# A change to a kernel

A Trainium2 kernel in Tile. Each change is traced through the code before it is run; then its result is given, and at the end why.

## The inputs

From the reference program:

~~~python
D_MODEL = 2048
BATCH = 1
SEQ = 512
DEPTH = 1
GRID_W = 64
CTX_LEN = 256
M_HEADS = 4
M_V = D_MODEL // 2
M_DV = M_V // M_HEADS
M_QK = M_V // 2
M_DQK = M_QK // M_HEADS
M_CHUNK = 64
R_W = D_MODEL // 2
R_N = 64
R_HEADS = R_W // R_N
R_LORA_W = 64
R_LORA_A = 64
R_LORA_G = 160
D_MIX = M_V + R_W
SPLIT_SIZES = (M_QK, M_QK, M_V, M_V, 4 * M_HEADS, R_W, R_W, R_W, 2 * R_LORA_W, 2 * R_LORA_A, R_LORA_G)
N_IN = 2 * M_QK + 2 * M_V + 4 * M_HEADS + 3 * R_W + 2 * R_LORA_W + 2 * R_LORA_A + R_LORA_G
D_FF = ((8 * D_MODEL // 3 + 255) // 256) * 256
NORM_EPS = 1e-6
GN_EPS = 64e-5
kernel_name = "hybrid_mlstm_rwkv7_prefix_dit_block"
_first_inputs = setup_inputs
_narrow_inputs = setup_inputs
~~~

The reference program's inputs, by name, type and shape:

~~~text
x: float32 [1, 512, 2048]
c: float32 [1, 2048]
ctx: float32 [1, 256, 2048]
c_ctx: float32 [2048]
w_mod: float32 [1, 2048, 12288]
b_mod: float32 [1, 12288]
g_norm1: float32 [1, 2048]
g_norm2: float32 [1, 2048]
w_in: float32 [1, 2048, 6576]
m_conv_w: float32 [1, 3, 1024]
m_conv_b: float32 [1, 1024]
m_gate_b: float32 [1, 4, 4]
m_norm_g: float32 [1, 1024]
r_w0: float32 [1, 2, 1024]
r_w_up: float32 [1, 2, 64, 1024]
r_a0: float32 [1, 2, 1024]
r_a_up: float32 [1, 2, 64, 1024]
r_g_up: float32 [1, 160, 1024]
r_k_k: float32 [1, 1024]
r_k_a: float32 [1, 1024]
r_r_k: float32 [1, 16, 64]
r_gn_w: float32 [1, 1024]
r_gn_b: float32 [1, 1024]
w_out: float32 [1, 2048, 2048]
f_w_up: float32 [1, 2048, 5632]
f_w_gate: float32 [1, 2048, 5632]
f_conv_w: float32 [1, 3, 3, 5632]
f_conv_b: float32 [1, 5632]
f_w_down: float32 [1, 5632, 2048]
g_final: float32 [2048]
~~~

## The kernel

This version passes the check below. Parts that the changes do not touch are left out, as marked.

~~~python
import math
import numpy as np
import concourse.bass as bass
import concourse.tile as tile
from concourse import mybir
F32 = mybir.dt.float32
F32R = mybir.dt.float32r
AF = mybir.ActivationFunctionType
ALU = mybir.AluOpType
PSUM = bass.MemoryType.PSUM
DRAM = bass.MemoryType.DRAM
P = 128
D = 2048
KT = D // P
NX = 512
NC_ = 256
# ... lines 17 to 20 left out
GF = 4
NG = FT // GF
MH = 4
DV = 256
NPAIR = 8
# ... lines 26 to 32 left out
T_MISC, T_LW, T_LA, T_R, T_KR, T_Q, T_K, T_O, T_LG = 0, 1, 2, 3, 11, 19, 23, 27, 35
# ... lines 34 to 42 left out
GCOL = {}
for _h in range(MH):
    GCOL[_h] = _h
    GCOL[32 + _h] = 4 + _h
    GCOL[64 + _h] = 8 + _h
# ... lines 48 to 54 stand in the diff
def body(tc, A, dbg=None):
    nc = tc.nc
    pe, dve, act, pool, sp = nc.tensor, nc.vector, nc.scalar, nc.gpsimd, nc.sync
    dbg = dbg or {}
    cnt = [0]
    def nm(s):
        cnt[0] += 1
        return f"{s}_{cnt[0]}"
    class Pool:
        def __init__(self, name, **kw):
            self.cm = tc.tile_pool(name=name, bufs=1, reuse_waits="tile", **kw)
            self.p = self.cm.__enter__()
        def __call__(self, tag, shape, bufs=1, dt=F32):
            return self.p.tile(list(shape), dt, tag=tag, name=nm(tag), bufs=bufs)
# ... lines 69 to 74 left out
    cst = Pool("cst")
    wp = Pool("wp")
    hp = Pool("hp")
    sm = Pool("sm")
    PB = {"acc": 2, "pre": 2, "ct": 1, "R": 3}
    def PS(tag, shape):
        return ps.tile(list(shape), F32, tag=tag, name=nm(tag), bufs=PB[tag])
    def DT(tag, shape, bufs=1):
        return dr.tile(list(shape), F32, tag=tag, name=nm(tag), bufs=bufs)
    def dump(name, ap):
        if name in dbg:
            sp.dma_start(dbg[name], ap)
    def cload(name, shape):
        t = cst("c_" + name, shape)
        sp.dma_start(t, A[name])
        return t
    rk = Pool("rk")
    rp = Pool("rp")
    cvec = rp("r_up", [P, KT, 2])
    sp.dma_start(cvec, A["cvec"])
    ones = cload("ones", [P, P])
    ctxv = [hp("H", [P, 8, NC_], 8) for _ in range(2)]
    for i in range(2):
        sp.dma_start(ctxv[i], A["ctxT"][:, 8 * i:8 * i + 8, :])
    selg = cload("selg", [P, 2])
    vecs = cload("vecs", [P, NV])
    ident = cload("ident", [P, P])
    bones = cload("bones", [P, P])
# ... lines 103 to 110 stand in the diff
        o = VO[name] + j
        return vecs[:, o:o + n]
    cpad = rp("r_kr", [P, KT, 32])
    pool.memset(cpad, 0.0)
    act.activation(cpad[:, :, 0:2], cvec, AF.Silu)
    csil = cst("csil", [P, KT])
    pool.tensor_copy(csil, cpad[:, :, 0])
    mod = cst("mod", [P, 96])
    modc = cst("modc", [P, 32])
    wm_tags = [("r_Gp", 2), ("r_KR", 1), ("r_BK", 1), ("t_X", 1), ("r_Gp", 2), ("t_Y", 1)]
    wm_i = [0]
    def ada_chunk(j):
        pt = PS("pre", [P, 512])
        def part(k, wm):
            c = k % 4
            pe.matmul(pt[32 * c:32 * c + 32, :], cpad[:, k, :], wm, start=k < 4, stop=k >= 12, tile_position=(0, 32 * c))
        for q in range(0, 8, 4):
            wm = hp("H", [P, 2, 2, 512], 8)
            sp.dma_start(wm, A["wmod"][j, q:q + 2].rearrange("q p g n -> p q g n"))
            for i in range(4):
                part(2 * q + i, wm[:, i // 2, i % 2, :])
            for i in range(2, 4):
                tg, nb = wm_tags[wm_i[0] % len(wm_tags)]
                wm_i[0] += 1
                wm = rp(tg, [P, 2, 512], nb)
                sp.dma_start(wm, A["wmod"][j, q + i])
                for g in range(2):
                    part(2 * (q + i) + g, wm[:, g, :])
        rs = sm("sq", [P, 512], 2)
        act.copy(rs, pt)
        pm = PS("R", [P, 4, 2])
        for i in range(4):
            pe.matmul(pm[:, i, :], rs[:, i * P:(i + 1) * P], selg, start=True, stop=True)
# ... lines 144 to 150 stand in the diff
        acc = sm("adacc", [P, 512], 2)
        for k in range(KT):
            wm = sm("am", [P, 512], 2)
            sp.dma_start(wm, A["wmod"][j, k // 2, :, k % 2, :])
            if k == 0:
                dve.tensor_scalar(acc, wm, csil[:, k:k + 1], None, ALU.mult)
            else:
                dve.scalar_tensor_tensor(acc, wm, csil[:, k:k + 1], acc, ALU.mult, ALU.add)
        late.append((j, acc))
    def ada_finish(j, acc):
        pm = PS("pre", [P, 4])
# ... lines 162 to 167 stand in the diff
        act.activation(dst, dst, AF.Exp, scale=-0.5)
        v = sm("sq", [P, 512], 2)
        dve.tensor_scalar(v[:, :n], src, scale, eps_ap, ALU.mult, ALU.add)
        dve.tensor_tensor(t[:, :n], dst, dst, ALU.mult)
        dve.scalar_tensor_tensor(t[:, :n], t[:, :n], -0.5, v[:, :n], ALU.mult, ALU.mult)
        dve.scalar_tensor_tensor(dst, t[:, :n], 1.5, dst, ALU.add, ALU.mult)
    def small_rsqrt(dst, src, scale, eps_ap, n, w):
        t = sm("srs" + w, [P, 8], 2)
        v = sm("srv" + w, [P, 8], 2)
        dve.tensor_scalar(v[:, :n], src, scale, eps_ap, ALU.mult, ALU.add)
        act.activation(t[:, :n], v[:, :n], AF.Ln)
        act.activation(dst, t[:, :n], AF.Exp, scale=-0.5)
# ... lines 180 to 191 stand in the diff
        act.activation(hi, t, AF.Identity, bias=sh)
        dve.scalar_tensor_tensor(lo, t, sh, hi.bitcast(F32), ALU.add, ALU.subtract)
    def split(t, hi, lo):
        act.copy(hi, t)
        dve.tensor_tensor(lo, t, hi.bitcast(F32), ALU.subtract)
    class HT:
        def __init__(self, n):
            self.n = n
            self.per = 4 * 512 // n
            self.hi, self.lo = [], []
            for _ in range(KT // self.per):
                for l in (self.hi, self.lo):
                    l.append(hp("H", [P, 4, 512], 8, F32R))
# ... lines 205 to 208 left out
        def h(self, k):
            return self._v(self.hi, k)
        def l(self, k):
            return self._v(self.lo, k)
    def modulated(src, rstd, gsc, sh, H, ks=range(KT)):
        for k in ks:
            t = sm("sq", [P, 512], 2)
            dve.scalar_tensor_tensor(t[:, :H.n], src(k), gsc[:, k:k + 1], rstd[:, :H.n], ALU.mult, ALU.mult)
            split_affine(t[:, :H.n], sh[:, k:k + 1], H.h(k), H.l(k))
    def wload(src, shape):
        with tc.high_priority(ahead_[0]):
            raw = wp("wraw", shape, 2)
# ... lines 221 to 227 stand in the diff
        if pt is None:
            pt = PS("acc", [P, 512])
        for half in range(2):
            hi, lo = wload(src[half], [P, 8, P])
            for k8 in range(8):
                k = half * 8 + k8
                pe.matmul(pt[:, :n], hi[:, k8, :], H.h(k), start=k == 0, stop=False)
                pe.matmul(pt[:, :n], hi[:, k8, :], H.l(k), start=False, stop=False)
                pe.matmul(pt[:, :n], lo[:, k8, :], H.h(k), start=False, stop=k == KT - 1)
        return pt
    def proj_cm(t, H):
        return proj(A["wcm"][t], H)
    def proj_tm(t, H, evac):
        ntt = H.n // P
        pts = [PS("acc", [P, 512]) for _ in range(ntt // 2)]
        for q in range(4):
            hi, lo = wload(A["wtm"][t, q], [P, 4, 256])
# ... lines 245 to 253 left out
        for tt in range(ntt):
# ... lines 255 to 269 left out
    rows_d = DT("rows_d", [2, MH, 4, NX])
    mlast = cst("mlast", [64, 2])
    tokb = cst("tokb", [P, 14, 8])
    em = cst("em", [P, 4, 8])
    RW = {0: slice(0, 4), 1: slice(32, 36)}
    def conv1d(pt, j, n, dst):
        act.activation(dst, pt[:, :n], AF.Identity, bias=V("cb", j), scale=V("cw", 8 + j))
        dve.scalar_tensor_tensor(dst[:, 1:n], pt[:, 0:n - 1], V("cw", j), dst[:, 1:n], ALU.mult, ALU.add)
        dve.scalar_tensor_tensor(dst[:, 0:n - 1], pt[:, 1:n], V("cw", 16 + j), dst[:, 0:n - 1], ALU.mult, ALU.add)
    def scan(out, d0, d1, init, op0, op1):
        dve.tensor_tensor_scan(out, d0, d1, init, op0, op1)
    def hslot(*sizes):
        t = hp("H", [P, 2048], 8)
        o = 0
        for z in sizes:
            yield t[:, o:o + z]
# ... lines 286 to 303 stand in the diff
            pe.transpose(pt[:, j, :], s, ident[0:64, 0:64])
        n = len(srcs)
# ... lines 306 to 357 stand in the diff
            act.copy(t[:, :n], pt[:, :n])
        else:
            act.activation(t[:, :n], pt[:, :n], fn)
        act.dma_start(dst, t[:, :n])
    def mlstm_v(h, H, dst):
        proj_tm(4 + h, H, lambda tt, s: keep(s, DV, dst[h, tt]))
    def mlstm_qk(i, H, dst):
# ... lines 365 to 379 stand in the diff
        pool.memset(va[:, :, DV:DV + 1], 1.0)
        sp.dma_start(nmask, A["nmask"])
        Em = {}
# ... lines 383 to 393 stand in the diff
                t0, t1 = (128 * j, NX) if d == 0 else (0, 128 * j + 128)
                ne = t1 - t0
                E = mid[:, 256 * d:256 * d + 256] if ne == 256 else big[:, pos[ne]:pos[ne] + ne]
                do = 128 * j - t0
                dg = E[:, do:do + 128]
                sp.dma_start(dg, rows_d[d, h, j:j + 1, 128 * j:128 * j + 128].to_broadcast([P, 128]))
                dve.scalar_tensor_tensor(dg, dg, tokb[:, 2 + j, dh:dh + 1], nmask[:, d, :], ALU.add, ALU.add)
                act.activation(dg, dg, AF.Exp)
                if t1 - t0 > 128:
                    jj, a0, a1 = (j + 1, 128 * j + 128, NX) if d == 0 else (j - 1, 0, 128 * j)
                    og = E[:, a0 - t0:a1 - t0]
                    sp.dma_start(og, rows_d[d, h, jj:jj + 1, a0:a1].to_broadcast([P, a1 - a0]))
                    act.activation(og, og, AF.Exp, bias=tokb[:, 6 + j, dh:dh + 1])
                Em[(d, 2 + j)] = (E, t0)
        sp.dma_start(qTx, qx_d[h])
        sp.dma_start(kTx[:, NC_:NC_ + NX], kx_d[h])
        sp.dma_start(va[:, :, 0:DV], vx_d[h].rearrange("a p v -> p a v"))
        if h == 0:
# ... lines 412 to 418 stand in the diff
                n = E.shape[-1]
                dve.scalar_tensor_tensor(E, pS[:, t0:t0 + n], QS, E, ALU.mult, ALU.mult)
        ssq = sm("m_ssq", [P, 4], 2)
        for tt in range(4):
# ... lines 423 to 429 stand in the diff
                    pe.matmul(pn, E[:, 128 * tt - t0:128 * tt - t0 + 128], (vc[:, j, :] if j < 2 else va[:, j - 2, :]), start=i == 0, stop=i == len(use) - 1)
                act.activation(dn[:, d:d + 1], pn[:, 256:257], AF.Abs)
# ... lines 432 to 453 stand in the diff
    lw = {}
    la = {}
    Mst = DT("Mst", [NPAIR, 2, P, 64])
    v_d = {"c": DT("v_c", [4, 2, P, 256]), "x": DT("v_x", [4, 4, P, 256])}
    class Unit:
        pass
    def vproj(p, H, seg):
        proj_tm(p, H, lambda tt, s: keep(s, 256, v_d[seg][p, tt]))
    def pair_shared(p, seg):
        n = NX if seg == "x" else NC_
        s = K()
        s.kr = rp("r_kr", [P, NX])
        s.kk = rp("r_kk", [P, NX])
        sp.dma_start(s.kr[:, :n], kr_d[seg][p])
        act.activation(s.kk[:, :n], s.kr[:, :n], AF.Copy, scale=V("rkk", p))
        sq = sm("sq", [P, 512], 2)
        act.activation(sq[:, :n], s.kk[:, :n], AF.Square)
        pn = PS("pre", [P, 512])
        pe.matmul(pn[:, :n], bones, sq[:, :n], start=True, stop=True)
        act.activation(sq[:, :n], pn[:, :n], AF.Ln, bias=BK12)
        act.activation(sq[:, :n], sq[:, :n], AF.Exp, scale=-0.5)
        dve.tensor_tensor(s.kk[:, :n], s.kk[:, :n], sq[:, :n], ALU.mult)
        if seg == "x":
            s.r = rp("r_r", [P, NX])
            sp.dma_start(s.r, r_d[p])
        s.up = rp("r_up", [P, 2, 2, P])
        sp.dma_start(s.up, A["rup"][p])
        return s
    def prep(p, s, seg, d=None):
# ... lines 483 to 495 left out
        for j, (pt, t, vn) in enumerate(((pw, sg, "w0"), (pa, a, "a0"))):
# ... lines 497 to 502 left out
        cum = rp("r_cum", [P, NX])
# ... lines 504 to 508 left out
        for d in dirs:
            rev = slice(None, None, -1) if d else slice(None)
# ... lines 511 to 520 left out
        act.activation(E2, cum, AF.Exp, scale=EH)
# ... lines 522 to 560 left out
        us = []
# ... lines 562 to 567 left out
    def tsolve(units):
        X = rp("t_X", [64, 32, 32], 1)
        Y = rp("t_Y", [64, 32, 32], 1)
        so = DT("ts_o", [2, 64, 32, 32], 4)
        off = [0, 32]
        def blocks(u, b):
            bs = slice(32 * b, 32 * b + 32)
            for g in range(u.nch // 4):
                q = u.p0 + b * u.q + 8 * g
                yield slice(q, q + 8), u.G_d[u.c0 // 4 + g, bs, :, :, bs].rearrange("s c h t -> (c h) s t")
        for u in units:
            u.q, u.p0, u.so = 2 * u.nch, off[u.d], so
            off[u.d] += 2 * u.q
            for b in range(2):
                for ps_, g in blocks(u, b):
                    sp.dma_start((X if u.d == 0 else Y)[ps_], g)
        assert off == [32, 64]
        dve.tensor_copy(X[32:64], Y[32:64].rearrange("p s t -> p t s"))
        T1 = rp("t_T", [64, 256], 1)
        x = X
        dve.memset(x.rearrange("p s t -> p (s t)")[:, 0:1024:33], 1.0)
        for t in range(30, 0, -1):
            m = 31 - t
            w = T1[:, 0:t * m].rearrange("p (s t) -> p s t", t=m)
            dve.tensor_tensor(w, x[:, 0:t, t:t + 1].to_broadcast([64, t, m]), x[:, t:t + 1, t + 1:32].to_broadcast([64, t, m]), ALU.mult)
            dve.tensor_tensor(x[:, 0:t, t + 1:32], x[:, 0:t, t + 1:32], w, ALU.add)
        act.copy(Y, x.rearrange("p s t -> p t s"))
        sp.dma_start(so[0], X)
        sp.dma_start(so[1], Y)
        for u in units:
            for b in range(2):
                for ps_, g in blocks(u, b):
                    sp.dma_start(g, (X if u.d == 0 else Y)[ps_])
    def chain_load(u, tt):
# ... lines 602 to 610 left out
        sp.dma_start(o.UV[64:128], v_d[u.seg][u.p // 2, tt, :, po:po + 128].rearrange("(b t) v -> t b v", b=2))
        fwd = u.d == 0
        fa, fb = (slice(0, 32), slice(32, 64)) if fwd else (slice(32, 64), slice(0, 32))
        XT = rk("t_XT", [64, 4, 32], 2)
        q = u.p0 + (0 if fwd else u.q) + 4 * tt
        sp.dma_start(XT[fa], u.so[1 if fwd else 0, q:q + 4].rearrange("a s t -> s a t"))
        pw = PS("ct", [64, 256])
# ... lines 618 to 620 left out
        ws = XT.rearrange("s a t -> s (a t)")
        act.copy(ws[fb], pw[fb, 0:128])
        for i in range(4):
            pe.matmul(px[fa, 32 * i:32 * i + 32], ws[fb, 32 * i:32 * i + 32], o.G[fb, i // 2, i % 2, fb], start=True, stop=True)
# ... lines 625 to 637 stand in the diff
        ci = c % 2
        UV = o.UV[:, ci, :]
        bank = PS("R", [P, 4, P])
        pR, pU, pM = (bank[:, i, :] for i in range(3))
        pU = pU[0:64]
        H2 = [slice(64 * h, 64 * h + 64) for h in range(2)]
        pe.matmul(pR[0:kc], o.KB[:, ci, 0:kc], u.M, start=True, stop=False, skip_group_check=True)
        for h, hs in enumerate(H2):
            pe.matmul(pR[0:64, hs], o.G[64:128, ci, h, 0:64], UV[64:128, hs], start=False, stop=True, skip_group_check=True)
        Rs = rk("r_Rs", [64, P], 2)
        act.copy(Rs, pR[0:64])
        for h, hs in enumerate(H2):
            pe.matmul(pU[:, hs], o.G[0:64, ci, h, 0:64], Rs[:, hs], start=False, stop=True, skip_group_check=True)
        act.copy(UV[0:64], pU)
        if not (x and last):
            pe.matmul(pM, o.KB[:, ci, kc:kc + 128], UV, start=not x, stop=True, skip_group_check=True)
# ... lines 654 to 671 stand in the diff
                ops.append((tt, chain_load(u, tt)))
# ... lines 673 to 679 stand in the diff
        dve.tensor_tensor(kd, kd, s.r, ALU.mult)
        rk2 = rk("r_rk2", [P, 2], 2)
        pool.tensor_scalar(rk2, bones2, V("rrk", p), None, ALU.mult)
        pb = PS("pre", [P, 4, 2])
        for tt in range(4):
            pe.matmul(pb[:, tt, :], kd[:, 128 * tt:128 * tt + 128], rk2, start=True, stop=True)
        bo = rk("r_bo", [P, 8], 6)
        act.copy(bo, pb.rearrange("p a b -> p (a b)"))
# ... lines 688 to 702 stand in the diff
        small_rsqrt(rs, mu, 1.0 / 64, BGN, 8, "r")
        dve.tensor_tensor(g4(y), g4(y), b8(rs), ALU.mult)
# ... lines 705 to 711 stand in the diff
        gs = sq.rearrange("p a b -> p (a b)")
        sp.dma_start(gs, g_d[p])
        pt = PS("ct", [P, 512])
        for tt in range(4):
            pe.transpose(pt[:, 128 * tt:128 * tt + 128], y[:, tt, :], ident)
        dve.scalar_tensor_tensor(gs, pt, V("gnb", p), gs, ALU.add, ALU.mult)
        sp.dma_start(yT[p], gs)
        dump(f"y{p}", gs)
    def half_cm(t, H, half, pt):
        hi, lo = wload(A["wcm"][t][half], [P, 8, P])
        for k8 in range(8):
            k = half * 8 + k8
            f = dict(stop=k8 == 7, skip_group_check=True)
            pe.matmul(pt, hi[:, k8, :], H.h(k), start=k8 == 0, **f)
            pe.matmul(pt, hi[:, k8, :], H.l(k), start=False, **f)
            pe.matmul(pt, lo[:, k8, :], H.h(k), start=False, **f)
    def half_tm(t, H, half, pt):
        for q in range(2 * half, 2 * half + 2):
            hi, lo = wload(A["wtm"][t, q], [P, 4, 256])
            for k4 in range(4):
                k = q * 4 + k4
                for tt in range(2):
                    o = pt[:, tt * 256:tt * 256 + 256]
                    xs = slice(tt * P, tt * P + P)
                    f = dict(stop=k % 8 == 7, skip_group_check=True)
                    pe.matmul(o, H.h(k)[:, xs], hi[:, k4, :], start=k % 8 == 0 and tt == 0, **f)
                    pe.matmul(o, H.l(k)[:, xs], hi[:, k4, :], start=False, **f)
                    pe.matmul(o, H.h(k)[:, xs], lo[:, k4, :], start=False, **f)
    ctx_plan = [("r_G", 6, ("cm", T_LW, T_LA))]
# ... lines 741 to 751 stand in the diff
                act.copy(d, pt)
            else:
                for i, t in enumerate(ts):
                    pt = PS("acc", [P, 512])
                    half_cm(t, H, 0, pt[:, 0:NC_])
                    act.copy(d[:, i * NC_:i * NC_ + NC_], pt[:, 0:NC_])
            part.append(d)
        return part
    def ctx_finish(H, part):
        for d, (_, _, (kind, *ts)) in zip(part, ctx_plan):
            if kind == "tm":
                pt = PS("acc", [P, 512])
                half_tm(ts[0], H, 1, pt)
                t = ev()
# ... lines 766 to 771 stand in the diff
                half_cm(T, H, 1, pt)
                t = ev()
                dve.tensor_tensor(t[:, 0:NC_], pt, d[:, i * NC_:i * NC_ + NC_], ALU.add)
                if T in (T_LW, T_LA):
                    q, tag, f = (lw, "w", AF.Tanh) if T == T_LW else (la, "a", AF.Copy)
                    q["c"] = rk("r_l" + tag, [P, NX], 1)[:, 0:NC_]
                    act.activation(q["c"], t[:, 0:NC_], f)
                elif T >= T_K:
                    conv1d(t[:, 0:NC_], 4 + T - T_K, NC_, t[:, NC_:2 * NC_])
# ... lines 781 to 787 stand in the diff
        ks = slice(8 * half, 8 * half + 8)
        for j in range(2 * half, 2 * half + 2):
            ada_chunk(j)
            ada_chunk(4 + j)
        for i, t in enumerate((mod, modc)):
            dve.scalar_tensor_tensor(gsc[:, ks, i], t[:, 16 + 8 * half:24 + 8 * half], 1.0, V("g1", 8 * half, 8), ALU.add, ALU.mult)
        if half == 0:
            Hc = HT(NC_)
# ... lines 796 to 810 stand in the diff
        pm = proj_cm(T_MISC, Hx)
        lg = [sm("am", [P, NX], 2) for _ in range(2)]
        act.activation(lg[1], pm, AF.Sigmoid)
        keep(pm, NX, mi_d["x"])
        act.activation(lg[0], proj_cm(T_LG, Hx), AF.Sigmoid)
        for p in range(NPAIR):
            gu = ev()[:, 0:2 * P].rearrange("p (a b) -> p a b", b=P)
            sp.dma_start(gu, A["rgup"][p])
            pg = PS("acc", [P, 512])
# ... lines 820 to 826 left out
        keep(proj_cm(T_R + p, Hx), NX, r_d[p])
    def x_head(h):
        mlstm_qk(h, Hx, qx_d)
        mlstm_qk(4 + h, Hx, kx_d)
# ... lines 831 to 871 stand in the diff
            x_pair(p + 1)
        if p == 0:
            for i, (t, q) in enumerate((("w", lw), ("a", la))):
                q["x"] = rk("r_l" + t, [P, NX], 1)
# ... lines 876 to 889 stand in the diff
    Hm = HT(NX)
    def mix(k):
        t = ev()
        sp.dma_start(t, hmT[k] if k < 8 else yT[k - 8])
        split(t, Hm.h(k), Hm.l(k))
    def out_half(m, half):
        pt = PS("acc", [P, 512])
        hi, lo = wload(A["wout"][m][half], [P, 8, P])
        for k8 in range(8):
            k = half * 8 + k8
            pe.matmul(pt, hi[:, k8, :], Hm.h(k), start=k8 == 0, stop=False)
            pe.matmul(pt, hi[:, k8, :], Hm.l(k), start=False, stop=False)
            pe.matmul(pt, lo[:, k8, :], Hm.h(k), start=False, stop=k8 == 7)
        return pt
    for k in range(8):
        mix(k)
    for m in range(KT):
        t = xload(m)
# ... lines 908 to 914 stand in the diff
    rk.close()
    gsc2 = cst("gsc2", [P, KT])
    dve.scalar_tensor_tensor(gsc2, mod[:, 64:80], 1.0, V("g2", 0, 16), ALU.add, ALU.mult)
    fp = Pool("fp")
    x1 = fp("x1", [P, KT, NX])
    for m in range(KT):
        sp.dma_start(x1[:, m, :], x1_d[m])
# ... lines 922 to 928 stand in the diff
    sp.dma_start(fvec, A["fvec"])
    up = [fp(f"upad{i}", [P, GH + 2, GW + 2]) for i in range(2)]
    for t in up:
        pool.memset(t, 0.0)
    def ff_tile(f):
        pu = proj(A["wup"][f], H2)
        u = up[f % 2]
        act.copy(u[:, 1:GH + 1, 1:GW + 1], pu.rearrange("p (a b) -> p a b", b=GW))
        pg = proj(A["wgate"][f], H2)
        cv = fp("f_cv", [P, GH, GW], 2)
        dve.tensor_scalar(cv, u[:, 0:GH, 0:GW], fvec[:, f, 0:1], fvec[:, f, 9:10], ALU.mult, ALU.add)
        for tap in range(1, 9):
            a, b = divmod(tap, 3)
            dve.scalar_tensor_tensor(cv, u[:, a:a + GH, b:b + GW], fvec[:, f, tap:tap + 1], cv, ALU.mult, ALU.add)
# ... lines 943 to 955 left out
    for g in range(NG):
        for f in range((g + 1) * GF, min((g + 1) * GF + ahead, FT)):
            ff[f] = ff_tile(f)
        for m2 in range(0, KT, 2):
            hi, lo = wload(A["wdn"][g, m2 // 2], [P, 2, GF, P])
            for m in range(2):
                pt = PS("acc", [P, 512])
                for k in range(GF):
                    th, tl = ff[g * GF + k]
                    pe.matmul(pt, hi[:, m, k, :], th, start=k == 0, stop=False)
                    pe.matmul(pt, hi[:, m, k, :], tl, start=False, stop=False)
                    pe.matmul(pt, lo[:, m, k, :], th, start=False, stop=k == GF - 1)
                xm = x1[:, m2 + m, :]
# ... lines 969 to 975 stand in the diff
        sp.dma_start(A["out"][m], t)
    for q in (fp, sm, hp, wp, cst):
        q.close()
    ps_cm.__exit__(None, None, None)
    dr_cm.__exit__(None, None, None)
def pack(I):
    f = np.float32
    c_ = np.ascontiguousarray
    tr = lambda w: c_(w.T.reshape(KT, P, -1).transpose(1, 0, 2))
    ch = lambda v: v.reshape(-1, P).T
    o = {}
    o["xT"] = tr(I["x"][0])
    o["ctxT"] = tr(I["ctx"][0])
    o["cvec"] = c_(np.stack([I["c"][0], I["c_ctx"]]).reshape(2, KT, P).transpose(2, 1, 0))
# ... lines 990 to 1056 left out
    rs = np.ones((P, NX + 1), f)
# ... lines 1058 to 1060 left out
def kernel(**inputs):
# ... lines 1062 to 1066 left out
    A = {k[3:]: nc.dram_tensor(k, v.shape, mybir.dt.from_np(v.dtype), kind="ExternalInput").ap() for k, v in arrays.items()}
    A["out"] = nc.dram_tensor("out_0", (KT, P, NX), F32, kind="ExternalOutput").ap()
# ... lines 1069 to 1073 left out
~~~

## The check

Each version is built for the chip and then run in the instruction-level simulator with its race detector on. The run must end, and the outputs must be finite and agree with the reference within bounds. A version can fail by a data race, a semaphore race, a deadlock, NaN or inf, wrong values, a read of memory that it has not written, or a refusal by the build. The simulator fills memory that was never written with NaN and refuses most reads of bytes that still belong to an earlier tile. Tile gives a tile its slot at its first write; tiles of one tag take their slots in the order in which the code first writes them, while other ready work may be reordered; a deadlock over slots is found when the kernel is built. The race detector takes semaphore waits and drains, with what follows from them, as order. Queue order serves between TensorE's matmuls and transposes, except in the row-tile case below; on another engine it does not order a compute instruction's write after an earlier compute instruction's read, whatever the distance. It also counts as data races, when nothing orders them, two engines on one PSUM bank and 32-partition quadrant, reads included; two matmuls from different row tiles of one tiling mode into one bank and quadrant; and two Pool instructions in which different Q7 cores both read or both write the same 16 partitions, the cores being counted from each operand's start partition. A wait on an engine's compute instruction covers its earlier compute instructions. Most reads of SBUF or PSUM bytes last written under another tensor's name are refused, padding included.

## Change 1, to the kernel above

~~~diff
--- before.py
+++ after.py
@@ -48,7 +48,10 @@
     GCOL[96 + _h] = 12 + _h
 LGCOL = [c for c in range(P) if c not in GCOL][:32]
 AHEAD = 3000
-AHEAD_X = 0
+AHEAD_X = 3000
+NEARLY = 2
+SPLIT_X = 1
+CTX_AT = (2, 4)
 TCOPT = dict(schedule_with_timeline_sim=True)
 class K:
     pass
@@ -103,8 +106,8 @@
     gmask = cload("gmask", [P, 2, P])
     reset = cload("reset", [P, NX + 1])
     bones2 = cload("bones2", [P, 2])
-    bconst = cst("bconst", [P, 4])
-    for j, v in enumerate((1.0, 1e-6, 1e-12, 64e-5)):
+    bconst = cst("bconst", [P, 5])
+    for j, v in enumerate((1.0, 1e-6, 1e-12, 64e-5, 0.0)):
         pool.memset(bconst[:, j:j + 1], v)
     B1, BN, BK12, BGN = (bconst[:, j:j + 1] for j in range(4))
     def V(name, j=0, n=1):
@@ -144,7 +147,7 @@
         for i, t in enumerate((mod, modc)):
             dve.tensor_tensor(t[:, 4 * j:4 * j + 4], pm[:, :, i], V("bmod", 4 * j, 4), ALU.add)
     late = []
-    ahead_ = [AHEAD]
+    ahead_ = [AHEAD, 1]
     def ada_late(j):
         while len(late) >= 2:
             ada_finish(*late.pop(0))
@@ -162,6 +165,8 @@
         for i in range(4):
             pe.matmul(pm[:, i:i + 1], acc[:, i * P:(i + 1) * P], ones[:, 0:1], start=True, stop=True)
         dve.tensor_tensor(mod[:, 4 * j:4 * j + 4], pm, V("bmod", 4 * j, 4), ALU.add)
+    def ev():
+        return sm("ev", [P, 512], 3)
     def rsqrt_big(dst, src, scale, eps_ap, n):
         t = sm("ev", [P, 512], 3)
         act.activation(dst, src, AF.Ln, bias=eps_ap, scale=scale)
@@ -180,12 +185,23 @@
         dve.tensor_tensor(t[:, :n], dst, dst, ALU.mult)
         dve.scalar_tensor_tensor(t[:, :n], t[:, :n], -0.5, v[:, :n], ALU.mult, ALU.mult)
         dve.scalar_tensor_tensor(dst, t[:, :n], 1.5, dst, ALU.add, ALU.mult)
-    def rstd_of(r, load, n):
+    def rstd_of(r, load, n, acc=False):
         pt = PS("pre", [P, 512])
-        for k in range(KT):
-            sq = sm("sq", [P, 512], 2)
-            act.activation(sq[:, :n], load(k), AF.Square)
-            pe.matmul(pt[:, :n], ones, sq[:, :n], start=k == 0, stop=k == KT - 1)
+        if acc:
+            su = ev()
+            for k in range(KT):
+                if k == 0:
+                    act.activation(su[:, :n], load(k), AF.Square)
+                    continue
+                sq = sm("sq", [P, 512], 2)
+                act.activation(sq[:, :n], load(k), AF.Square)
+                dve.tensor_tensor(su[:, :n], su[:, :n], sq[:, :n], ALU.add)
+            pe.matmul(pt[:, :n], ones, su[:, :n], start=True, stop=True)
+        else:
+            for k in range(KT):
+                sq = sm("sq", [P, 512], 2)
+                act.activation(sq[:, :n], load(k), AF.Square)
+                pe.matmul(pt[:, :n], ones, sq[:, :n], start=k == 0, stop=k == KT - 1)
         rsqrt_big(r[:, :n], pt[:, :n], 1.0 / D, BN, n)
         return r
     def split_affine(t, sh, hi, lo):
@@ -221,7 +237,9 @@
             sp.dma_start(raw, src)
             hi = wp("whi", shape, 2, F32R)
             lo = wp("wlo", shape, 2, F32R)
-            split(raw, hi, lo)
+            n = shape[1] // ahead_[1]
+            for i in range(0, shape[1], n):
+                split(raw[:, i:i + n], hi[:, i:i + n], lo[:, i:i + n])
         return hi, lo
     def proj(src, H, pt=None):
         n = H.n
@@ -286,18 +304,23 @@
             o += z
         assert o <= 2048
     def gates(seg, n):
-        mi, t, lf, z4 = hslot(NX, NX, NX, NX)
-        lf, z4 = lf[0:64], z4[0:64]
+        mi, T = (rk("r_y", [P, NX], 2) for _ in range(2))
+        lf, b = (sm("adacc", [P, NX], 2)[0:64] for _ in range(2))
+        t, mm = T[64:128], T[0:64]
         sp.dma_start(mi[:, :n], mi_d[seg])
         act.activation(mi[:, :n], mi[:, :n], AF.Identity, bias=V("gb"))
-        act.activation(t[64:128, :n], mi[64:128, :n], AF.Abs)
-        act.activation(t[64:128, :n], t[64:128, :n], AF.Exp, scale=-1.0)
-        act.activation(t[64:128, :n], t[64:128, :n], AF.Ln, bias=B1[64:128])
-        dve.scalar_tensor_tensor(lf[:, :n], mi[64:128, :n], 0.0, t[64:128, :n], ALU.min, ALU.subtract)
-        b1, b2, mm, ext = (a[0:64] for a in hslot(NX, NX, NX, NC_ + 1))
-        for a in (z4, mm, b1, b2):
-            pool.memset(a, 0.0)
-        return mi, lf, z4, b1, b2, mm, ext
+        act.activation(t[:, :n], mi[64:128, :n], AF.Abs)
+        act.activation(t[:, :n], t[:, :n], AF.Exp, scale=-1.0)
+        act.activation(t[:, :n], t[:, :n], AF.Ln, bias=B1[64:128])
+        dve.scalar_tensor_tensor(lf[:, :n], mi[64:128, :n], 0.0, t[:, :n], ALU.min, ALU.subtract)
+        pool.memset(mm, 0.0)
+        pool.memset(b, 0.0)
+        return mi[0:64], lf, b, mm
+    def after_key(d, dst, lf, mi):
+        rev = slice(None) if d else slice(None, None, -1)
+        scan(dst[:, rev], bconst[RW[d], 4:5].to_broadcast(list(dst.shape)), lf[:, rev], 0.0, ALU.add, ALU.add)
+        dve.tensor_tensor(dst, dst, lf, ALU.subtract)
+        dve.tensor_tensor(dst, dst, mi, ALU.add)
     def to_tok(cols, srcs):
         pt = PS("pre", [P, 8, 64])
         for j, s in enumerate(srcs):
@@ -306,52 +329,37 @@
         for d in range(2):
             act.copy(tokb[:, cols:cols + n, 4 * d:4 * d + 4], pt[:, 0:n, 32 * d:32 * d + 4])
     def gates_ctx():
-        mi, lf, z4, b3, _, mm, ext = gates("c", NC_)
+        mi, lf, b3, mm = gates("c", NC_)
         for d in range(2):
             r = RW[d]
             rev = slice(None, None, -1) if d else slice(None)
-            irev = slice(None) if d else slice(None, None, -1)
             m = mm[r, 0:NC_]
             scan(m[:, rev], lf[r, 0:NC_][:, rev], mi[r, 0:NC_][:, rev], 0.0, ALU.add, ALU.max)
             e = NC_ - 1 if d == 0 else 0
             dve.tensor_copy(mlast[r, 0:1], m[:, e:e + 1])
-            x = ext[r, 0:NC_ + 1]
-            dve.memset(x[:, NC_:NC_ + 1] if d == 0 else x[:, 0:1], 0.0)
-            o = x[:, 0:NC_] if d == 0 else x[:, 1:NC_ + 1]
-            scan(o[:, irev], z4[r, 0:NC_], lf[r, 0:NC_][:, irev], 0.0, ALU.add, ALU.add)
-            ex = x[:, 1:NC_ + 1] if d == 0 else x[:, 0:NC_]
-            dve.tensor_tensor(b3[r, 0:NC_], mi[r, 0:NC_], ex, ALU.add)
+            after_key(d, b3[r, 0:NC_], lf[r, 0:NC_], mi[r, 0:NC_])
         to_tok(0, [b3[:, 0:128], b3[:, 128:256]])
     def gates_x():
-        mi, lf, z4, b1, b2, mm, ext = gates("x", NX)
-        cum = list(hslot(NX, NX, NX, NX))
+        mi, lf, b2, mm = gates("x", NX)
         for d in range(2):
             r = RW[d]
             rev = slice(None, None, -1) if d else slice(None)
-            irev = slice(None) if d else slice(None, None, -1)
             m = mm[r]
             scan(m[:, rev], lf[r][:, rev], mi[r][:, rev], mlast[r, 0:1], ALU.add, ALU.max)
             for j in range(4):
                 bs = slice(128 * j, 128 * j + 128)
                 ts_ = slice(128 * j, NX) if d == 0 else slice(0, 128 * j + 128)
-                cj = cum[j][r]
+                cj = sm("am", [P, NX], 2)[r]
                 o, a = cj[:, ts_], lf[r, ts_]
                 n = o.shape[-1]
-                scan(o[:, rev], z4[r, 0:n], a[:, rev], 0.0, ALU.add, ALU.add)
-                dve.tensor_tensor(b1[r, bs], mi[r, bs], cj[:, bs], ALU.subtract)
+                scan(o[:, rev], bconst[r, 4:5].to_broadcast([4, n]), a[:, rev], 0.0, ALU.add, ALU.add)
+                after_key(d, b2[r, bs], lf[r, bs], mi[r, bs])
+                dve.tensor_tensor(mi[r, bs], mi[r, bs], cj[:, bs], ALU.subtract)
                 dve.tensor_tensor(o, o, m[:, ts_], ALU.subtract)
-                x = ext[r, 0:129]
-                dve.memset(x[:, 128:129] if d == 0 else x[:, 0:1], 0.0)
-                q = x[:, 0:128] if d == 0 else x[:, 1:129]
-                scan(q[:, irev], z4[r, 0:128], lf[r, bs][:, irev], 0.0, ALU.add, ALU.add)
-                ex = x[:, 1:129] if d == 0 else x[:, 0:128]
-                dve.tensor_tensor(b2[r, bs], mi[r, bs], ex, ALU.add)
                 sp.dma_start(rows_d[d, :, j, ts_], o)
-        to_tok(2, [q[:, 128 * j:128 * j + 128] for q in (b1, b2) for j in range(4)])
+        to_tok(2, [q[:, 128 * j:128 * j + 128] for q in (mi, b2) for j in range(4)])
         to_tok(10, [mm[:, 128 * j:128 * j + 128] for j in range(4)])
         act.activation(em, tokb[:, 10:14, :], AF.Exp, scale=-1.0)
-    def ev():
-        return sm("ev", [P, 512], 3)
     def keep(pt, n, dst, fn=None):
         t = ev()
         if fn is None:
@@ -365,15 +373,29 @@
         t = ev()
         conv1d(proj_cm(T_Q + i, H), i, H.n, t[:, :H.n])
         sp.dma_start(dst[i % 4], t[:, :H.n])
-    def mlstm_head(h):
-        qTx, kTx, vc = hslot(NX, NC_ + NX, 2 * 257)
-        va, mid, nmask = hslot(4 * 257, NX, 2 * P)
-        hn, *sos = hslot(4 * DV, NX, NX)
-        bigs = list(hslot(1024, 1024))
-        Es = list(hslot(NX, NX, NX, NX))
-        vc, va = (t.rearrange("p (a v) -> p a v", v=257) for t in (vc, va))
-        hn = hn.rearrange("p (a v) -> p a v", v=DV)
-        nmask = nmask.rearrange("p (a v) -> p a v", v=P)
+    def mlstm_head(h, early):
+        if early:
+            nps = "pre"
+            qTx, mid = rp("r_kr", [P, NX]), rp("r_kk", [P, NX])
+            kt = rp("r_KR", [P, 1024])
+            kTx, t = kt[:, 0:NC_ + NX], kt[:, NC_ + NX:]
+            hns = [rp("r_kd", [P, 2, DV], 2) for _ in range(2)]
+            va, vc = rp("r_Gp", [P, 4, 257], 2), rp("r_E1", [P, 2, 257])
+            nmask = rp("r_up", [P, 2, P])
+            bigs = [rp("r_BK", [P, 1024]), rp("r_Gp", [P, 1024], 2)]
+            Es = [rp(g, [P, NX]) for g in ("r_sg", "r_a", "r_cum", "r_t1")]
+        else:
+            nps = "acc"
+            qk, mid, t = hslot(2 * NX + NC_, NX, DV)
+            qTx, kTx = qk[:, 0:NX], qk[:, NX:]
+            hn = qk[:, 0:4 * DV].rearrange("p (a v) -> p a v", v=DV)
+            hns = [hn[:, 0:2], hn[:, 2:4]]
+            va, vc, nmask = hslot(4 * 257, 2 * 257, 2 * P)
+            vc, va = (a.rearrange("p (a v) -> p a v", v=257) for a in (vc, va))
+            nmask = nmask.rearrange("p (a v) -> p a v", v=P)
+            bigs = list(hslot(1024, 1024))
+            Es = list(hslot(NX, NX, NX, NX))
+        hn = [a[:, i] for a in hns for i in range(2)]
         sp.dma_start(kTx[:, 0:NC_], kc_d[h])
         sp.dma_start(vc[:, :, 0:DV], vc_d[h].rearrange("a p v -> p a v"))
         pool.memset(vc[:, :, DV:DV + 1], 1.0)
@@ -383,11 +405,11 @@
         for d in range(2):
             dh = 4 * d + h
             base = 0 if d == 0 else 3
-            for c in range(2):
-                E = Es[2 * d + c]
-                sp.dma_start(E, rows_d[d, h, base:base + 1, :].to_broadcast([P, NX]))
-                act.activation(E, E, AF.Exp, bias=tokb[:, c, dh:dh + 1])
-                Em[(d, c)] = (E, 0)
+            E = Es[2 * d]
+            sp.dma_start(E, rows_d[d, h, base:base + 1, :].to_broadcast([P, NX]))
+            for c in (1, 0):
+                act.activation(Es[2 * d + c], E, AF.Exp, bias=tokb[:, c, dh:dh + 1])
+                Em[(d, c)] = (Es[2 * d + c], 0)
             big = bigs[d]
             pos = {512: 0, 384: 512, 128: 896}
             for j in range(4):
@@ -412,7 +434,7 @@
             dump("q0", qTx)
             dump("k0", kTx[:, NC_:])
         for j in range(6):
-            pS = PS("acc", [P, 512])
+            pS = PS("pre", [P, 512])
             pe.matmul(pS, kTx[:, 128 * j:128 * j + 128], qTx, start=True, stop=True)
             for d in range(2):
                 E, t0 = Em[(d, j)]
@@ -423,7 +445,7 @@
             nums = []
             dn = sm("m_dn", [P, 2], 2)
             for d in range(2):
-                pn = PS("acc", [P, 257])
+                pn = PS(nps, [P, 257])
                 use = [0, 1] + [2 + j for j in range(4) if (j <= tt if d == 0 else j >= tt)]
                 for i, j in enumerate(use):
                     E, t0 = Em[(d, j)]
@@ -432,22 +454,19 @@
                 nums.append(pn)
             dve.tensor_tensor(dn, dn, em[:, tt, h::4], ALU.max)
             dve.reciprocal(dn, dn)
-            t = ev()[:, 0:DV]
             act.activation(t, nums[0][:, 0:DV], AF.Copy, scale=dn[:, 0:1])
-            dve.scalar_tensor_tensor(hn[:, tt, :], nums[1][:, 0:DV], dn[:, 1:2], t, ALU.mult, ALU.add)
-            act.activation(t, hn[:, tt, :], AF.Square, accum_out=ssq[:, tt:tt + 1])
-        if h == 0:
-            dump("hmraw0", hn)
+            dve.scalar_tensor_tensor(hn[tt], nums[1][:, 0:DV], dn[:, 1:2], t, ALU.mult, ALU.add)
+            act.activation(t, hn[tt], AF.Square, accum_out=ssq[:, tt:tt + 1])
         rs = sm("m_rs", [P, 4], 2)
         small_rsqrt(rs, ssq, 1.0 / DV, BN, 4, "m")
         for tt in range(4):
-            dve.tensor_scalar(hn[:, tt, :], hn[:, tt, :], rs[:, tt:tt + 1], None, ALU.mult)
+            dve.tensor_scalar(hn[tt], hn[tt], rs[:, tt:tt + 1], None, ALU.mult)
         for half in range(2):
-            so = sos[half]
+            so = rp("r_r", [P, NX]) if early else ev()
             sp.dma_start(so, so_d[2 * h + half])
-            pt = PS("acc", [P, 512])
+            pt = PS(nps, [P, 512])
             for tt in range(4):
-                pe.transpose(pt[:, 128 * tt:128 * tt + 128], hn[:, tt, 128 * half:128 * half + 128], ident)
+                pe.transpose(pt[:, 128 * tt:128 * tt + 128], hn[tt][:, 128 * half:128 * half + 128], ident)
             dve.scalar_tensor_tensor(so, pt, V("mng", 2 * h + half), so, ALU.mult, ALU.mult)
             sp.dma_start(hmT[2 * h + half], so)
             dump(f"hm{2 * h + half}", so)
@@ -625,13 +644,13 @@
         dve.tensor_copy(o.G[fa, :, :, fb], px[fa].rearrange("p (c h t) -> p c h t", h=2, t=32))
         return o
     def chain_init(u):
-        u.M = rk(f"r_M{u.d}", [P, P], 2)
+        u.M = rk(f"r_M{u.d}", [P, P], 4)
         pool.memset(u.M, 0.0)
         if u.seg == "x":
             for h in range(2):
                 hs = slice(64 * h, 64 * h + 64)
                 sp.dma_start(u.M[hs, hs], Mst[u.p, u.d, hs, :])
-            u.y = rk(f"r_y{u.d}", [P, 4, 128], 2)
+            u.y_d = DT("yr_d", [4, P, 128], 16)
     def chain_step(u, o, c, last):
         x = u.seg == "x"
         kc = 128 if x else 64
@@ -654,18 +673,20 @@
         if x:
             for h, hs in enumerate(H2):
                 pe.matmul(pR[64:128, hs], o.G[:, ci, h, 64:128], UV[:, hs], start=False, stop=True, skip_group_check=True)
-            act.copy(u.y[64 * (c % 2):64 * (c % 2) + 64, c // 2, :], pR[64:128])
+            act.copy(o.y[64 * ci:64 * ci + 64], pR[64:128])
             if last:
                 return
         for hs in H2:
             dve.scalar_tensor_tensor(u.M[hs, hs], u.M[hs, hs], u.gC[hs, u.c0 + c:u.c0 + c + 1], pM[hs, hs], ALU.mult, ALU.add)
             if last:
                 sp.dma_start(Mst[u.p, u.d, hs, :], u.M[hs, hs])
-    def chain(us):
+    def chain(us, mid):
         for u in us:
             chain_init(u)
         n = us[0].nch // 2
         for i in range(n):
+            if i == n // 2:
+                mid()
             ops = []
             for u in us:
                 tt = i if u.d == 0 else n - 1 - i
@@ -673,7 +694,12 @@
             for j in range(2):
                 for u, (tt, o) in zip(us, ops):
                     c = 2 * tt + (j if u.d == 0 else 1 - j)
+                    if u.seg == "x" and j == 0:
+                        o.y = rk("r_yt", [P, 128], 4)
                     chain_step(u, o, c, i == n - 1 and j == 1)
+            for u, (tt, o) in zip(us, ops):
+                if u.seg == "x":
+                    sp.dma_start(u.y_d[tt], o.y)
     def bonus(p, uf, ub, s):
         kd = uf.kd
         dve.tensor_tensor(kd, kd, ub.kd, ALU.add)
@@ -688,15 +714,16 @@
         return bo
     def finalize_pair(p, uf, ub, bo):
         po = (p % 2) * 128
-        y = uf.y
+        y, sq = (rk("r_y", [P, 4, 128], 2) for _ in range(2))
+        for t, u in ((y, uf), (sq, ub)):
+            sp.dma_start(t, u.y_d.rearrange("a p v -> p a v"))
         g4 = lambda t: t.rearrange("p a (h c) -> p (a h) c", h=2)
         b8 = lambda t: t[:, :, None].to_broadcast([P, 8, 64])
-        dve.tensor_tensor(y, y, ub.y, ALU.add)
+        dve.tensor_tensor(y, y, sq, ALU.add)
         mu = rk("r_mu", [P, 8], 2)
         dve.tensor_reduce(mu, g4(y), mybir.AxisListType.X, ALU.add)
         dve.tensor_scalar(mu, mu, 1.0 / 64, None, ALU.mult)
         dve.tensor_tensor(g4(y), g4(y), b8(mu), ALU.subtract)
-        sq = ub.y
         act.activation(sq, y, AF.Square)
         dve.tensor_reduce(mu, g4(sq), mybir.AxisListType.X, ALU.add)
         rs = rk("r_rs", [P, 8], 1)
@@ -705,7 +732,7 @@
         gw = rk("r_gw", [P, P], 1)
         sp.dma_start(gw, A["gnw"][:, 128 * p:128 * p + 128].to_broadcast([P, P]))
         dve.tensor_tensor(y, y, gw[:, None, :].to_broadcast([P, 4, P]), ALU.mult)
-        vt = ub.y
+        vt = sq
         sp.dma_start(vt, v_d["x"][p // 2, :, :, po:po + 128].rearrange("a p v -> p a v"))
         dve.tensor_tensor(g4(vt), g4(vt), b8(bo), ALU.mult)
         dve.tensor_tensor(y, y, vt, ALU.add)
@@ -741,11 +768,11 @@
     for p in range(0, NPAIR, 2):
         ctx_plan += [(("r_KB", "r_G")[p // 2 % 2], 6, ("tm", p // 2)), (("r_KB", "r_G")[p // 2 % 2], 6, ("cm", T_KR + p, T_KR + p + 1))]
     ctx_plan += [("r_G", 6, ("cm", T_MISC)), ("r_KB", 6, ("cm", T_K, T_K + 1)), ("r_KB", 6, ("cm", T_K + 2, T_K + 3))]
-    ctx_plan += [(f"r_y{h % 2}", 2, ("tm", 4 + h)) for h in range(MH)]
+    ctx_plan += [(("r_y", "am")[h // 2], 2, ("tm", 4 + h)) for h in range(MH)]
     def ctx_half(H):
         part = []
         for tag, bufs, (kind, *ts) in ctx_plan:
-            d = rk(tag, [P, 512], bufs)
+            d = (sm if tag == "am" else rk)(tag, [P, 512], bufs)
             if kind == "tm":
                 pt = PS("acc", [P, 512])
                 half_tm(ts[0], H, 0, pt)
@@ -766,6 +793,7 @@
                 dve.tensor_tensor(t, pt, d, ALU.add)
                 dst = v_d["c"][ts[0]] if ts[0] < 4 else vc_d[ts[0] - 4]
                 sp.dma_start(dst.rearrange("a p v -> p a v"), t.rearrange("p (a v) -> p a v", v=256))
+                yield
                 continue
             for i, T in enumerate(ts):
                 pt = PS("acc", [P, 512])[:, 0:NC_]
@@ -781,7 +809,12 @@
                     sp.dma_start(kc_d[T - T_K], t[:, NC_:2 * NC_])
                 else:
                     sp.dma_start(mi_d["c"] if T == T_MISC else kr_d["c"][T - T_KR], t[:, 0:NC_])
+            yield
     rc = rstd_of(rp("r_r", [P, 512]), lambda k: ctxv[k // 8][:, k % 8, :], NC_)
+    def xload(k):
+        t = ev()
+        sp.dma_start(t, A["xT"][:, k, :])
+        return t
     gsc = cst("gsc", [P, KT, 2])
     Hc = None
     for half in range(2):
@@ -796,15 +829,47 @@
         modulated(lambda k: ctxv[k // 8][:, k % 8, :], rc, gsc[:, :, 1], modc[:, 0:16], Hc, range(8 * half, 8 * half + 8))
         if half == 0:
             part = ctx_half(Hc)
-    ctx_finish(Hc, part)
-    def xload(k):
-        t = ev()
-        sp.dma_start(t, A["xT"][:, k, :])
-        return t
-    rx = rstd_of(sm("adacc", [P, 512], 2), xload, NX)
+            rx = rstd_of(sm("adacc", [P, 512], 2), xload, NX, True)
+    solve_q, chain_q = [], []
+    fin_q = []
+    def do_finalize():
+        while fin_q:
+            p, us, bo = fin_q.pop(0)
+            finalize_pair(p, us[0], us[1], bo)
+    def do_chain(n=1):
+        if len(chain_q) >= n:
+            job = [t for _ in range(n) for t in chain_q.pop(0)]
+            chain([u for _, us, _ in job for u in us], do_finalize)
+            fin_q.extend(t for t in job if t[2] is not None)
+    def do_solve():
+        if solve_q:
+            job = solve_q.pop(0)
+            tsolve([u for _, us, _ in job for u in us])
+            chain_q.append(job)
+    def ctx_job(p):
+        do_chain()
+        job = []
+        for pp in range(p, p + 2):
+            s = pair_shared(pp, "c")
+            job.append((pp, prep(pp, s, "c"), None))
+        do_solve()
+        solve_q.append(job)
+    def x_job(p):
+        if p < 2:
+            do_chain()
+        else:
+            do_chain(2)
+        s = pair_shared(p, "x")
+        us = prep(p, s, "x", 0) + prep(p, s, "x", 1)
+        job = [(p, us, bonus(p, us[0], us[1], s))]
+        do_solve()
+        solve_q.append(job)
+    for i, _ in enumerate(ctx_finish(Hc, part)):
+        if i in CTX_AT:
+            ctx_job(2 * CTX_AT.index(i))
+    ahead_[:] = AHEAD_X, SPLIT_X
     Hx = HT(NX)
     modulated(xload, rx, gsc[:, :, 0], mod[:, 0:16], Hx)
-    ahead_[0] = AHEAD_X
     def x_first():
         for i, (T, f) in enumerate(((T_LW, AF.Tanh), (T_LA, None))):
             keep(proj_cm(T, Hx), NX, l_d[i], f)
@@ -831,41 +896,13 @@
         mlstm_v(h, Hx, vx_d)
         for i in range(2 * h, 2 * h + 2):
             keep(proj_cm(T_O + i, Hx), NX, so_d[i], AF.Sigmoid)
-    solve_q, chain_q = [], []
-    def do_chain(n=1):
-        if len(chain_q) >= n:
-            job = [t for _ in range(n) for t in chain_q.pop(0)]
-            chain([u for _, us, _ in job for u in us])
-            for p, us, bo in job:
-                if bo is not None:
-                    finalize_pair(p, us[0], us[1], bo)
-    def do_solve():
-        if solve_q:
-            job = solve_q.pop(0)
-            tsolve([u for _, us, _ in job for u in us])
-            chain_q.append(job)
-    def ctx_job(p):
-        do_chain()
-        job = []
-        for pp in range(p, p + 2):
-            s = pair_shared(pp, "c")
-            job.append((pp, prep(pp, s, "c"), None))
-        do_solve()
-        solve_q.append(job)
-    def x_job(p):
-        if p < 2:
-            do_chain()
-        else:
-            do_chain(2)
-        s = pair_shared(p, "x")
-        us = prep(p, s, "x", 0) + prep(p, s, "x", 1)
-        job = [(p, us, bonus(p, us[0], us[1], s))]
-        do_solve()
-        solve_q.append(job)
     x_first()
-    for p in range(0, NPAIR, 2):
+    for p in range(2 * len(CTX_AT), NPAIR, 2):
         ctx_job(p)
-        ada_late(8 + p // 2)
+    gates_ctx()
+    gates_x()
+    for j in range(4):
+        ada_late(8 + j)
     x_pair(0)
     for p in range(NPAIR):
         if p + 1 < NPAIR:
@@ -876,14 +913,15 @@
                 sp.dma_start(q["x"], l_d[i])
         x_job(p)
         ada_late(12 + p)
+    do_solve()
     for h in range(MH):
         x_head(h)
-    do_solve()
-    do_chain(2)
-    gates_ctx()
-    gates_x()
-    for h in range(MH):
-        mlstm_head(h)
+        if h == NEARLY - 1:
+            do_chain(2)
+            for i in range(NEARLY):
+                mlstm_head(i, True)
+    for h in range(NEARLY, MH):
+        mlstm_head(h, False)
     assert not chain_q and not solve_q
     while late:
         ada_finish(*late.pop(0))
@@ -908,7 +946,7 @@
         pt = out_half(m, 0)
         dve.scalar_tensor_tensor(t, pt, mod[:, 32 + m:33 + m], t, ALU.mult, ALU.add)
         sp.dma_start(x1_d[m], t)
-    ahead_[0] = AHEAD
+    ahead_[:] = AHEAD, 1
     for k in range(8, 16):
         mix(k)
     rp.close()
@@ -922,7 +960,7 @@
         pt = out_half(m, 1)
         dve.scalar_tensor_tensor(x1[:, m, :], pt, mod[:, 32 + m:33 + m], x1[:, m, :], ALU.mult, ALU.add)
     dump("x1", x1)
-    r2 = rstd_of(ev(), lambda k: x1[:, k, :], NX)
+    r2 = rstd_of(sm("adacc", [P, 512], 2), lambda k: x1[:, k, :], NX, True)
     H2 = HT(NX)
     modulated(lambda k: x1[:, k, :], r2, gsc2, mod[:, 48:64], H2)
     fvec = fp("fvec", [P, FT, 10])
@@ -969,7 +1007,7 @@
                 dve.scalar_tensor_tensor(xm, pt, mod[:, 80 + m2 + m:81 + m2 + m], xm, ALU.mult, ALU.add)
         for f in range((g + 1) * GF + ahead, min((g + 2) * GF, FT)):
             ff[f] = ff_tile(f)
-    r3 = rstd_of(ev(), lambda k: x1[:, k, :], NX)
+    r3 = rstd_of(sm("adacc", [P, 512], 2), lambda k: x1[:, k, :], NX, True)
     for m in range(KT):
         t = fp("xt", [P, NX], 2)
         dve.scalar_tensor_tensor(t, x1[:, m, :], V("gf", m), r3, ALU.mult, ALU.mult)
~~~

### Trace

1. The diff, in order.
   - Constants: `AHEAD_X` becomes 3000; `NEARLY = 2`, `SPLIT_X = 1`, `CTX_AT = (2, 4)` are new.
   - `bconst` gains column 4, value 0.0. `ahead_` becomes a two-element list. `ev` moves up.
   - `rstd_of` gains `acc`: sums of squares go into an `ev` tile, with one matmul into `pre`.
   - `wload` splits in a loop over pieces, here one piece.
   - `gates`, `gates_ctx`, `gates_x`: `H` slots give way to `r_y`, `adacc`, `am`; new `after_key`.
   - `mlstm_head(h, early)`: `rp` tags when early, four `H` slots otherwise; PSUM `pre` or `acc`; `hn` is a list; `E` is loaded once per direction.
   - `chain_init`, `chain_step`, `chain`: `r_M` has 4 slots, y goes through `r_yt` to DRAM `y_d` (16 slots), and `mid` is a callback.
   - `finalize_pair` loads y from DRAM into two `r_y` tiles.
   - `ctx_plan` uses `r_y` and `am`; `ctx_finish` is a generator.
   - Queues: new `fin_q` and `do_finalize`; ctx jobs run inside `ctx_finish`; gates run early; two heads run after `x_head(1)`.
   - `r2` and `r3` sit in `adacc`.

2. `rstd_of` with `acc`. `ev` has 3 slots and `xload` also takes `ev`. Can `su` starve the loads? At k=0 the argument `load(0)` runs first, so first writes come as t0, su, t1, t2. `su` holds one slot until `pe.matmul(pt[:, :n], ones, su[:, :n], start=True, stop=True)`, and the loads alternate through the other two. Slots come from those that are free, so the loop advances. `rsqrt_big` takes its `ev` tile after that matmul. `rx` keeps one of two `adacc` slots until `modulated(xload, rx, ...)`; the next `adacc` users are the gates, after that read. For `r2` and `r3`, `late` has been emptied.

3. `bconst`: columns 0 to 4 are all memset by the five-value loop. In `after_key`, the inputs `bconst[RW[d], 4:5]` and `lf` both start at partition 0 (d=0) or 32 (d=1), so they share a quadrant. For d=0 the reversed scan forms the inclusive suffix sum of `lf`; subtracting `lf` makes it exclusive; adding `mi` gives the old `ex + mi`. For d=1 the forward scan does the same for the prefix. In `gates_x`, `after_key` reads `mi[r, bs]` before `dve.tensor_tensor(mi[r, bs], mi[r, bs], cj[:, bs], ALU.subtract)` replaces it. Values agree.

4. Gate tiles: `T[64:128]` is written by the Abs activation, `T[0:64]` by memset. `scalar_tensor_tensor` reads `mi[64:128]` and `t`, both starting at 64. `to_tok` reads all 64 rows of `mi`, written by the load and the Identity activation; `b` and `mm` were memset. `mi_d["x"]` is written in `x_first` and `mi_d["c"]` in `ctx_finish`, both earlier. No unwritten row remains.

5. `ctx_plan` slots. `r_G` holds items 0, 3, 4, 7, 8, 9 (six); `r_KB` holds 1, 2, 5, 6, 10, 11 (six); `r_y` holds 12 and 13; `am` holds 14 and 15. Does a ctx job inside `ctx_finish` need `r_G` or `r_KB`? Part of `prep` and of `chain_load` is left out. At i=2, `ctx_job(0)` finds both queues empty. At i=4, `ctx_job(2)` finds `chain_q` still empty, preps, then solves job 0. No `chain_load` runs before the generator ends. Its data are ready: item 0 gives `lw`, `la`; items 1 and 2 give v 0 and kr 0, 1; items 3 and 4 give v 1 and kr 2, 3. No cycle is visible.

6. `mlstm_head` early. `t` is `kt[:, 768:]`, 256 wide, equal to `DV`. `va` and `bigs[1]` take the two `r_Gp` slots. `mid` is 512 wide, and `256*d:256*d+256` fits. `pre` has 2 slots: a head needs two `pn` at once, and `pS` is finished by then. `[P, 257]` F32 is 1028 bytes, within a 2 KiB bank. The loop `for c in (1, 0)` reads `E` into its sibling first and overwrites `E` last. No operand fault.

7. `mlstm_head` late. `qk` 1280 + 512 + 256 = 2048; the second slot is 1028 + 514 + 256 = 1798. `hn` overlays `qTx` and part of `kTx`, written only after the six `pS` matmuls have been coded; both are views of one tile, so the dependency is tracked. The four slots fit in eight.

8. Chain output. Each x step group takes one `r_yt` per unit, four units, four slots. `act.copy(o.y[64 * ci:64 * ci + 64], pR[64:128])` covers both halves after j=0 and j=1, then `u.y_d[tt]` is stored. Each of the four trips stores one tt, so `y_d` is fully written. The `r_y` and `r_yt` bytes replace 8192 bytes of `r_y0`/`r_y1`: 4096 + 2048 + 2048 for the added `r_M` slots gives 8192, so growth there is zero.

9. The job queues, by hand.
   - After `ctx_job(6)`: `chain_q` = [c2], `solve_q` = [c3].
   - `x_job(0)` chains c2 and solves c3. `x_job(1)` chains c3 and solves x0.
   - `x_job(2)`: one entry, `do_chain(2)` does nothing; `chain_q` becomes [x0, x1].
   - `x_job(3)` chains x0 and x1; afterwards `fin_q` = [0, 1].
   - `x_job(5)` chains x2 and x3; `mid` finalizes 0 and 1; then `fin_q` = [2, 3].
   - `x_job(7)` chains x4 and x5; `mid` finalizes 2 and 3; then `fin_q` = [4, 5]. `chain_q` = [x6], `solve_q` = [x7].
   - `do_solve()` gives `chain_q` = [x6, x7].
   - After `x_head(1)`, `do_chain(2)` runs.

   The `r_bo` slots: at `x_job(4)` pairs 0 to 4 are live, five of six, and the same count holds at `x_job(6)`. That closes.

10. What does the last chain finalize? For x, `nch` is 8, n is 4, and `mid()` is called at i == 2. At that point `fin_q` is [4, 5], so `yT[4]` and `yT[5]` are written. Only after `chain` returns does `fin_q.extend(...)` add 6 and 7. Is there a later call? `do_finalize` is named only in its definition and in `chain([...], do_finalize)`. After the last `do_chain(2)` come the early heads, `x_head(2)` and `x_head(3)`, the late heads, then `assert not chain_q and not solve_q`, which does not test `fin_q`, and `while late:`. `Hm = HT(NX)` follows directly, as line 889 of the old numbering is the end of that hunk. No further `do_chain` exists.

11. Consequence. The only printed writer of `yT` is `sp.dma_start(yT[p], gs)` in `finalize_pair`, and it never runs for p = 6, 7. The reader is `sp.dma_start(t, hmT[k] if k < 8 else yT[k - 8])`. Under `for k in range(8, 16): mix(k)`, k = 14 and 15 read `yT[6]` and `yT[7]`, DRAM bytes that nothing has written. The declaration of `yT` is left out, but no initialisation would make these values right. They feed `out_half(m, 1)` for every m, so NaN fill would reach `x1` throughout.

12. Weighing. Slots, gate arithmetic, PSUM use and the chain stores close on the printed lines. The lost finalization of pairs 6 and 7 is certain on every schedule. It is met first as a load of never-written DRAM in `mix(14)`; NaN in the output would only be its later effect. The forecast is a read of unwritten memory.

Verdict before the run: it reads memory that it has not written, or goes out of bounds (chance of passing: 3 in 100).

### Result

The version produced NaN or inf.

~~~text
NonfiniteError: y_d_32_128 has 65536 nan elements, 100%
~~~

## Trying a fix

Steps 10 and 11 found this fault. The 65536 elements, all NaN, equal one 128 by 512 `yT` block; `y_d_32_128` is likely its left-out DRAM name. The repair must drain `fin_q` once after the last chain, before `mix(14)`.

~~~diff
--- before.py
+++ after.py
@@ -921,7 +921,8 @@
             for i in range(NEARLY):
                 mlstm_head(i, True)
+            do_finalize()
     for h in range(NEARLY, MH):
         mlstm_head(h, False)
-    assert not chain_q and not solve_q
+    assert not chain_q and not solve_q and not fin_q
     while late:
         ada_finish(*late.pop(0))
~~~

The added call pops pairs 6 and 7, so all eight `yT` blocks are written while `rk` is open. It takes the two `r_y` slots, one `ct` bank and `r_bo` tiles already held; the 16 `yr_d` slots match eight pairs with two directions. No space is added. The remaining risk is a wrong value or a race in the new head or gate code that the NaN hid. Chance of passing: 85 in 100.

The patched version passed the check.

The pass confirms that the missing drain was the whole failure; the patched version was not run on a chip. The patch cures the fault and gives up nothing of the change: the earlier pairs are still finalized from `mid`. Directly after `do_chain(2)`, before the early heads, the code shows another place for the call. The extended assert guards the same slip at build and was not tested alone.

## Why change 1 failed

The deciding rule comes from the code: each item appended to a queue needs a drain after its own append and before the first reader of its result. That unwritten memory holds NaN is a stated rule of the check.

The replaced `do_chain` called `finalize_pair` straight after `chain` for every x job of its own, which protected the last pairs.

On a chip the fault would do harm too: two of the sixteen mixed blocks would be stale DRAM (not run).

The trace in hindsight. Steps 9 and 10 decided it. Recounted, their queue contents and the five live `r_bo` slots of six hold, and so do step 5's slot lists and step 8's 8192 bytes.

Step 12 is false in one point: "The forecast is a read of unwritten memory", which the verdict repeats. The result is a report of NaN instead. The cause was right.

The patched version's pass settles the doubts of steps 2 to 8 for the simulator, including those that step 5 left open over the unseen parts of `prep` and `chain_load`.

To carry over. When a change defers work into a queue drained from a callback in the next job, run the queue by hand to the last job. Check that a drain follows the final append and precedes the first reader of the result.
